# A change to a kernel

A Trainium2 kernel in raw Bass. Each change is traced through the code before it is run; then its result is given, and at the end why.

## The inputs

From the reference program:

~~~python
D_MODEL = 1024
BATCH = 1
SEQ = 256
DEPTH = 2
HEAD_DIM = 64
ROPE_THETA = 10000.0
RET_HEADS = 4
RET_DK = 64
RET_DV = 64
RET_CHUNK = 128
SWA_Q_HEADS = 6
SWA_KV_HEADS = 2
SWA_WINDOW = 128
SWA_BLOCK = 128
MLA_HEADS = 6
MLA_Q_RANK = 384
MLA_KV_RANK = 256
MLA_NOPE = 64
MLA_ROPE = 32
MLA_V = 64
MLA_BLOCK = 128
RET_W = RET_HEADS * RET_DV
SWA_W = SWA_Q_HEADS * HEAD_DIM
MLA_W = MLA_HEADS * MLA_V
D_MIX = RET_W + SWA_W + MLA_W
IN_SIZES = (
    RET_HEADS * RET_DK,
    RET_HEADS * RET_DK,
    RET_W,
    RET_W,
    SWA_Q_HEADS * HEAD_DIM,
    SWA_KV_HEADS * HEAD_DIM,
    SWA_KV_HEADS * HEAD_DIM,
    MLA_Q_RANK,
    MLA_KV_RANK,
    MLA_ROPE,
)
IN_COLS = sum(IN_SIZES)
N_EXPERTS = 16
N_GROUPS = 4
EXPERTS_PER_GROUP = N_EXPERTS // N_GROUPS
TOP_K = 2
D_EXPERT = 256
DEEPNORM_ALPHA = (2 * DEPTH) ** 0.25
DEEPNORM_BETA = (8 * DEPTH) ** -0.25
LN_EPS = 1e-5
RMS_EPS = 1e-6
NEG_INF = -1e30
DEPTH_2 = 1
N_ATTN_HEADS = 8
ATTN_WIDTH = N_ATTN_HEADS * HEAD_DIM
def setup_inputs(seed=0):
    out = dict(first_inputs(seed))
    for name, value in second_inputs(seed + 1).items():
        if name != "x":
            out[name + "_2"] = value
    return out
def setup_inputs(seed=0):
    import zlib
    import numpy as np
    out = dict(_drawn_inputs(seed))
    spreads = {}
    factors = {'ret_gn_w': 8.0,
     'swa_sinks': 8.0,
     'mla_q_norm_w': 5.343,
     'mla_kv_norm_w': 5.265,
     'norm1_g_2': 4.31,
     'conv_b_2': 6.33,
     'b_rg_2': 38.221,
     'b_ig_2': 32.626,
     'q_norm_g_2': 8.0,
     'k_norm_g_2': 8.0,
     'norm2_g_2': 9.439}
    for name, (base, spread) in spreads.items():
        noise = np.random.default_rng([zlib.crc32(name.encode()), seed]).standard_normal(out[name].shape)
        drawn = base * np.exp(spread * noise) if base else spread * noise
        out[name] = __import__('jax').numpy.asarray(drawn.astype(out[name].dtype))
    for name, factor in factors.items():
        out[name] = (out[name] * factor).astype(out[name].dtype)
    return out
~~~

## The kernel

This version passes the check below. Parts that the changes do not touch are left out, as marked.

~~~python
from contextlib import ExitStack
import numpy as np
import concourse.bass as bass
from concourse import mybir
P = 128
SEQ, D, NL = 256, 1024, 2
T = SEQ // P
KD = D // P
HD = 64
RET_H, SWA_H, SWA_KV, MLA_H = 4, 6, 2, 6
Q_RANK, KV_RANK, NOPE, ROPE_D, MLA_VD = 384, 256, 64, 32, 64
DQ = NOPE + ROPE_D
# ... lines 13 to 16 left out
ST_H, CONV, D_FF, LRU_W = 8, 4, 4096, 512
FF_CHUNK = 256
N_CHUNK = D_FF // FF_CHUNK
ST_GROUP = 4
# ... lines 21 to 40 left out
    ("mla_q0", 2), ("mla_q1", 1), ("mla_q2", 3),
    ("mla_k0", 6), ("mla_k1", 7), ("mla_k2", 5), ("mla_v0", 4), ("mla_v1", 0),
    ("mla_s1_0", 2), ("mla_s1_1", 1), ("mla_s1_2", 3), ("mla_s0_0", 6), ("mla_s0_1", 7),
    ("ret_s0", 5), ("ret_s1", 4), ("ret_s2", 0), ("ret_s3", 5),
    ("swa_pT0", 4), ("swa_pT1", 0), ("swa_pT2", 4), ("swa_pT3", 0), ("swa_pT4", 4), ("swa_pT5", 0),
    ("swa_o0", 6), ("swa_o1", 7), ("ret_o", 5), ("ret_oT", 4),
    ("mix0", 0), ("mix1", 1), ("mix2", 2), ("mix3", 3),
    ("mla_pT0", 6), ("mla_pT1", 4), ("mla_pT2", 6), ("mla_pT3", 4), ("mla_pT4", 6), ("mla_pT5", 4),
    ("mla_o0", 7), ("mla_o1", 5),
    ("x1T0", 6), ("x1T1", 7), ("x1T2", 5), ("x1T3", 4),
    ("router", 0), ("rank", 1),
    ("ga0", 2), ("ga1", 3), ("ga2", 5), ("ga3", 6), ("ga4", 1), ("ga5", 2), ("ga6", 3), ("ga7", 5),
    ("gb0", 6), ("gb1", 1), ("gb2", 2), ("gb3", 3), ("gb4", 5), ("gb5", 6), ("gb6", 1), ("gb7", 2),
    ("selT0", 4), ("selT1", 0), ("selT2", 7),
    ("gu0", 4), ("gu1", 0), ("hT", 1), ("sc", 5), ("sa0", 2), ("sa1", 3), ("sb0", 6), ("sb1", 7),
    ("y0", 6), ("y1", 7), ("y2", 5), ("y3", 4),
]
FINAL_JOBS = [
    ("n1T0", 0), ("n1T1", 1), ("n1T2", 2), ("n1T3", 3),
    ("q0", 6), ("q1", 7), ("k0", 5), ("k1", 4),
    ("ssq0", 0), ("ssq1", 1), ("ssq2", 2), ("ssq3", 3),
    ("xl0", 0), ("z0", 6), ("z1", 7), ("z2", 5), ("z3", 4), ("xl1", 1), ("gl0", 2),
# ... lines 63 to 69 stand in the diff
    ("m0", 0), ("m1", 1), ("m2", 2), ("m3", 3),
    ("ff0", 6), ("ff1", 7),
]
UNIT_JOBS = ("lat0", "lat1", "lat2", "swa_v", "ret_q", "ret_k", "swa_q01", "swa_q2k")
UNIT_W = (256, 256, 192, 128, 256, 256, 256, 256, 256, 256)
UNITS_OF_SLOT = (4, 3, 3)
OUT_ORDER = (1, 2, 0, 3)
FIRST_PART, SECOND_PART = slice(0, KD // 2), slice(KD // 2, KD)
PROJ_PAIRS = (0, 512, 1536, 2048, 1024)
PROJ_JOBS = ("q0", "q1", "k0", "k1", "xl0", "xl1", "gl0", "gl1")
REPEATED = {"gu0": N_UNIT // 2, "gu1": N_UNIT // 2, "hT": N_UNIT, "sa0": 3, "sa1": 3,
            "ff0": N_CHUNK // 2, "ff1": N_CHUNK // 2}
N_PAIR, N_RAW = 4, 6
SMALL = N_SLOT - 1
STEPS = ([(slot, rank, j) for j in range(PER_GRP) for slot, rank in ((SMALL, 3), (0, 0), (1, 0))]
         + [(slot, rank, j) for slot, rank in ((2, 1), (3, 2)) for j in range(PER_GRP)])
LAST_STEP = {(rank, j): n for n, (_, rank, j) in enumerate(STEPS)}
LAST_RANK = STEPS[-1][1]
SLOT_JOBS = {0: (("sa0", "sa1"), 0), 1: (("sb0", "sb1"), 0), SMALL: (("sc",), 0), 2: (("sa0", "sa1"), 1), 3: (("sa0", "sa1"), 2)}
SMALL_RANK = 3
FIRST_BLOCK = 2
def split_schedule():
# ... lines 92 to 156 left out
    for name, bank in jobs:
# ... lines 158 to 160 left out
def tables():
    pos = np.arange(SEQ, dtype=np.float32)
    row = np.arange(P)
    def rope_table(dim, first_row):
        half = dim // 2
        inv = (10000.0 ** (-np.arange(0, dim, 2, dtype=np.float32) / np.float32(dim))).astype(np.float32)
        ang = (pos[None, :] * inv[(row - first_row) % half][:, None]).astype(np.float32)
        sign = np.where((row - first_row) % dim < half, -1.0, 1.0)[:, None]
# ... lines 169 to 208 left out
class Link:
    def __init__(self, eng, sem, start=0):
        self.eng, self.sem, self.start, self.n = eng, sem, start, 0
    def note(self, ins):
        ins.then_inc(self.sem, 1)
        self.n += 1
    def __call__(self, ins):
        self.note(ins)
        self.eng.wait_ge(self.sem, self.start + self.n)
def build(nc, a, out):
    ctx = ExitStack()
    with ctx:
# ... lines 221 to 233 left out
        LNB = sb("LNB", [P, 2, D])
        WA = region("WA", [P, 9472])
        WE = region("WE", [P, 12480])
        WB = region("WB", [P, KD * D])
# ... lines 238 to 327 left out
        st_qT, st_kT, st_v = ar.take(4, SEQ), ar.take(4, SEQ), ar.take(T, 512)
# ... lines 329 to 331 left out
        xn = LNB[:, :, :]
# ... lines 333 to 338 left out
        stS = tb("decay").rearrange("p (h c) -> p h c", h=ST_GROUP)
# ... lines 340 to 379 left out
        def free(name, l, m=0):
            bank, n = count_of(name, l)
            return psum_read[bank], n + m + 1
        def full(name, l, m=0):
            bank, n = count_of(name, l)
            return psum_full[bank], n + m + 1
        def read(name, l, m=0):
            bank, n = count_of(name, l)
            return psum_read[bank], n + m + 2
        def bank(name):
            return psum[(in_layer if name in in_layer else in_final)[name][0]]
        def made(name):
            return psum_full[(in_layer if name in in_layer else in_final)[name][0]], 1
        def took(name):
            return psum_read[(in_layer if name in in_layer else in_final)[name][0]], 1
        ident_in, tab_in, router_in, final_in, bd_in = (sem(n) for n in ("ident_in", "tab_in", "router_in", "final_in", "bd_in"))
        wout2_in = sem("wout2_in")
# ... lines 397 to 429 left out
        dve_moe, dve_fin, act_fin = sem("dve_moe"), sem("dve_fin"), sem("act_fin")
        proj_in = [sem(f"proj_in{s}") for s in range(2)]
        proj_high, proj_low = ([sem(f"proj_{n}{s}") for s in range(3)] for n in ("high", "low"))
        rms_rooted, rms_rows = sem("rms_rooted"), sem("rms_rows")
# ... lines 434 to 447 left out
        def unit(m):
            return m + 1
# ... lines 450 to 488 left out
        def _(sp):
            for t in range(T):
                sp.dma_start(X[:, t, :], a["x"][0, t * P:(t + 1) * P, :]).then_inc(x_in[t], 16)
            for l in range(NL):
                w = a["w_in"][bass.ds(l, 1)].rearrange("o (p k) n -> p (o k) n", k=KD)
                sp.wait_ge(raw_free, l + 1)
                for half, landed in enumerate((raw0_in, raw0b_in)):
                    part = slice(half * KD // 2, (half + 1) * KD // 2)
# ... lines 497 to 531 left out
                        dst = raw[b % N_RAW].rearrange("p (k n) -> p k n", k=KD // 2)
                    sp.dma_start(dst, src).then_inc(blk_in[b % N_RAW], 16)
                sp.wait_ge(x1_ready, (l + 1) * T)
                sp.dma_start(LNB[:, 0, :], a["ln2_g"][bass.ds(l, 1)].rearrange("o n -> (o n)").partition_broadcast(P)).then_inc(ln2_in, 16)
                sp.dma_start(LNB[:, 1, :], a["ln2_b"][bass.ds(l, 1)].rearrange("o n -> (o n)").partition_broadcast(P)).then_inc(ln2_in, 16)
                group_of = {}
                sp.wait_ge(order_ready, l + 1)
                for b in BLOCKS:
                    rank = BLOCK_KIND[b][1]
                    if rank not in group_of:
                        group_of[rank] = sp.value_load(ranked_group[0:1, rank:rank + 1], min_val=0, max_val=N_GRP - 1)
                    load_block(b)
            w2 = a["w_in_2"][0].rearrange("(p k) n -> p k n", k=KD)
            for p, col in enumerate(PROJ_PAIRS):
                if p < 2:
                    sp.wait_ge(*rested(BLOCK_AT["BD"[p], LAST_RANK, PER_GRP - 1], NL - 1))
                else:
                    u = 2 * p - 3
                    sp.wait_ge(proj_low[u % 3], u // 3 + 1)
                s = proj_slot(2 * p)
                sp.dma_start(w_gu[s], w2[:, :, col:col + 512]).then_inc(proj_in[s], 16)
            wo = a["w_out_2"][0].rearrange("(c p) n -> p c n", p=P)
# ... lines 554 to 560 stand in the diff
                    :, :, bass.ds(c * FF_CHUNK, FF_CHUNK)]).then_inc(up_in[s], 16)
            def load_ff_down(c, s):
                sp.dma_start(w_dn[s], a["w_down_2"][0].rearrange("(g c p) n -> g p c n", c=2, p=P)[
                    bass.ds(c, 1)].rearrange("g p c n -> p (g c) n")).then_inc(down_in[s], 16)
            for s in range(2):
                load_up(s, s)
                load_ff_down(s, s)
            def next_ff_up(m, s):
                sp.wait_ge(low_made[s], unit(m - 1))
                load_up(2 * m + s, s)
            def next_ff_down(m, s):
                sp.wait_ge(low_made[2 + s], unit(m - 1))
                load_ff_down(2 * m + s, s)
            for s in range(2):
                next_ff_up(1, s)
            with sp.Fori(1, N_CHUNK // 2 - 1) as m:
                for s in range(2):
                    next_ff_up(m + 1, s)
                    next_ff_down(m, s)
            for s in range(2):
                next_ff_down(N_CHUNK // 2 - 1, s)
            o = out.rearrange("o (t p) d -> p (o t) d", p=P)
# ... lines 583 to 588 left out
        def _(pool):
# ... lines 590 to 631 left out
            with nc.allow_non_contiguous_dma(reason="small vectors"):
                for n, name in enumerate(("w_rg_2", "w_ig_2")):
                    for half in range(2):
                        pool.dma_start(w_bd[half * HD:(half + 1) * HD, n, :, half * HD:(half + 1) * HD],
                                       a[name][0].rearrange("(c h) i o -> h i c o", h=2)[half]).then_inc(bd_in, 16)
# ... lines 637 to 651 left out
            def mask_soft(h):
                pool.wait_ge(soft, h + 1)
                v = stS[:, h % ST_GROUP, :].rearrange("p (b c) -> p b c", c=P)[:, 0:3:2, :]
# ... lines 655 to 659 left out
            for h in range(ST_GROUP):
                mask_soft(h)
            for h in range(ST_GROUP):
                mask_weights(h)
            for h in range(ST_GROUP, ST_H):
                mask_soft(h)
            for h in range(ST_GROUP, ST_H):
                mask_weights(h)
        @block.scalar
        def _(act):
# ... lines 670 to 683 left out
            def high_up(slot, raw):
                nc.scalar.copy(WH_up[slot], raw).then_inc(high_made[slot], 1)
            def high_down(slot, s, loaded, n):
                act.wait_ge(loaded[s], n * 16)
                nc.scalar.copy(WH_dn[slot], w_dn[s]).then_inc(high_made[slot], 1)
            def high_proj(u):
# ... lines 690 to 698 left out
                nc.scalar.copy(PH[u % 3][:, :, :], raw_proj(u)).then_inc(proj_high[u % 3], 1)
# ... lines 700 to 711 left out
            def first_part_high(l):
                act.wait_ge(raw0_in, (l + 1) * 16)
                nc.scalar.copy(QH[0][:, FIRST_PART, 0:256], w_gate[0][:, FIRST_PART, :]).then_inc(first_high, 1)
            def second_part_high(l):
                act.wait_ge(raw0b_in, (l + 1) * 16)
                nc.scalar.copy(QH[0][:, SECOND_PART, 0:256], w_gate[0][:, SECOND_PART, :]).then_inc(unit_high[0], 1)
            for l in range(NL):
                def high_unit(u):
# ... lines 720 to 727 left out
                    for rows, cols, raw in unit_parts(u):
                        ins = nc.scalar.copy(as_raw(QH[u % 3][:, rows, cols], raw), raw)
                    ins.then_inc(unit_high[u % 3], 1)
                def high_block(*key):
# ... lines 732 to 736 left out
                    nc.scalar.copy(BH[pair_of(b)][:, :], raw[b % N_RAW]).then_inc(blk_high[pair_of(b)], 1)
                def high_x(n):
                    act.wait_ge(*full(f"xT{n}", l))
                    nc.scalar.copy(XTH[:, 2 * n:2 * n + 2, :], bank(f"xT{n}")[:, :]).then_inc(xt_high, 1)
# ... lines 741 to 759 left out
                nc.scalar.copy(swa_v, bank("swa_v")[:, 0:T * P]).then_inc(*took("swa_v"))
                high_unit(6)
                act.wait_ge(*full("ret_q", l))
                nc.scalar.copy(ret_qT, bank("ret_q")[:, :]).then_inc(*took("ret_q"))
                high_unit(7)
                act.wait_ge(*full("ret_k", l))
                nc.scalar.copy(ret_kT, bank("ret_k")[:, :]).then_inc(*took("ret_k"))
# ... lines 767 to 769 left out
                if l == 0:
                    nc.scalar.copy(before_r[:, :], tb("before"))
                    nc.scalar.copy(ones_r[:, :], ones).then_inc(counts_in, 1)
# ... lines 773 to 783 left out
                nc.scalar.copy(swa_kT, bank("swa_q2k")[:, SEQ:2 * SEQ]).then_inc(*took("swa_q2k"))
                for t in range(T):
                    act.wait_ge(*full(f"ret_vg{t}", l))
                    nc.scalar.copy(ret_v[:, t, :], bank(f"ret_vg{t}")[:, 0:256])
                    nc.scalar.activation(ret_g[:, t, :], bank(f"ret_vg{t}")[:, 256:512], ACT.Silu).then_inc(*took(f"ret_vg{t}"))
                act.wait_ge(*full("mla_kr", l))
                nc.scalar.copy(mla_kT[turn, :, :], spread(bank("mla_kr")[turn, 0:SEQ], 1, [P - NOPE, MLA_H, SEQ])).then_inc(*took("mla_kr"))
                exp_and_ln()
                softmax_exp("swa", l, swa_p1, swa_p0, 1.0)
                for n in range(3):
                    act.wait_ge(*full(f"mla_k{n}", l))
                    nc.scalar.copy(mla_kT[0:NOPE, 2 * n:2 * n + 2, :], bank(f"mla_k{n}")[0:NOPE, :]).then_inc(*took(f"mla_k{n}"))
                for t in range(T):
                    act.wait_ge(*full(f"mla_v{t}", l))
                    nc.scalar.copy(mla_v[:, t, :], bank(f"mla_v{t}")[:, 0:MLA_H * MLA_VD]).then_inc(*took(f"mla_v{t}"))
                act.wait_ge(ret_roped, (l + 1) * 2)
                act.wait_ge(wout_in, (l + 1) * 4 * 16)
                def high_out(c):
                    part = slice(2 * c, 2 * c + 2)
                    nc.scalar.copy(OUT_H[:, part, :], out_raw.rearrange("p (c n) -> p c n", c=KD)[:, part, :]).then_inc(out_high, 1)
                for c in OUT_ORDER[:3]:
                    high_out(c)
                for h in range(0, 6, 2):
                    act.wait_ge(*full(f"swa_pT{h}", l))
                    nc.scalar.copy(swa_pT[:, h, :], bank(f"swa_pT{h}")[:, 0:3 * P]).then_inc(*took(f"swa_pT{h}"))
                act.wait_ge(*full("swa_o0", l))
                nc.scalar.copy(ATT_H[:, 2:4, :], bank("swa_o0")[:, :]).then_inc(att_high, 1)
                act.wait_ge(*full("swa_o1", l))
                nc.scalar.copy(ATT_H[:, 4, :], bank("swa_o1")[:, 0:SEQ]).then_inc(att_high, 1)
# ... lines 813 to 823 left out
                nc.scalar.copy(ATT_H[:, 0:2, :], bank("ret_oT")[:, :]).then_inc(att_high, 1)
                for h in range(0, 6, 2):
                    act.wait_ge(*full(f"mla_pT{h}", l))
                    nc.scalar.copy(mla_pT[:, h, :], bank(f"mla_pT{h}")[:, 0:3 * P]).then_inc(*took(f"mla_pT{h}"))
                act.wait_ge(*full("mla_o0", l))
                nc.scalar.copy(ATT_H[:, 5:7, :], bank("mla_o0")[:, :]).then_inc(att_high, 1)
                act.wait_ge(*full("mla_o1", l))
                nc.scalar.copy(ATT_H[:, 7, :], bank("mla_o1")[:, 0:SEQ]).then_inc(att_high, 1)
                deviations(l, 0)
                def high_rows(t):
                    act.wait_ge(x1_ready, l * T + t + 1)
                    nc.scalar.copy(X1H[:, t, :], X[:, t, :]).then_inc(rows_high, 1)
                def features_of(n):
                    act.wait_ge(*full(f"x1T{n}", l))
                    nc.scalar.copy(XT[:, 4 * (n % 2):4 * (n % 2) + 4, token(n // 2)], bank(f"x1T{n}")[:, :]).then_inc(*took(f"x1T{n}"))
# ... lines 839 to 844 left out
                def selection_T(n):
                    act.wait_ge(*full(f"selT{n}", l))
                    nc.scalar.copy(SELT[:, n * 512:(n + 1) * 512], bank(f"selT{n}")[:, :]).then_inc(*took(f"selT{n}"))
                for k in range(KD):
                    act.wait_ge(*full(f"ga{k}", l))
                    nc.scalar.copy(XSA[:, 0, k, :], bank(f"ga{k}")[:, 0:2 * P]).then_inc(gathered, 1)
                selection_T(0)
                for k in range(KD):
                    act.wait_ge(*full(f"gb{k}", l))
                    nc.scalar.copy(XSC[:, k, :], bank(f"gb{k}")[:, 2 * P:2 * P + SMALL_W]).then_inc(small_gathered, 1)
                    nc.scalar.copy(XSB[:, :, 0, k, :], bank(f"gb{k}")[:, 0:2 * P].rearrange("p (g q) -> p g q", g=2)).then_inc(gathered, 1)
# ... lines 856 to 863 left out
                def hidden_high(n):
                    act.wait_ge(*full("hT", l, n))
                    if STEPS[n][0] == SMALL:
                        nc.scalar.copy(small_hid[n % 2], bank("hT")[:, 0:P]).then_inc(*took("hT"))
                    else:
                        nc.scalar.copy(HTH[n % 2][:, :], bank("hT")[:, 0:2 * P]).then_inc(hid_high, 1)
                def slot_high(slot):
                    jobs, m = SLOT_JOBS[slot]
                    for half, job in enumerate(jobs):
                        act.wait_ge(*full(job, l, m))
                        dst = YC[:, 0, :] if slot == SMALL else Y[slot][:, 0, half * 512:(half + 1) * 512]
                        nc.scalar.copy(dst, bank(job)[:, :]).then_inc(y_high, 1)
# ... lines 876 to 897 left out
            link = Link(act, act_fin)
            def rms_rows_of(n):
                for t in range(T):
                    r, half = rss[:, t:t + 1], rss_half[:, t:t + 1]
# ... lines 902 to 905 left out
                    else:
                        act.wait_ge(*read(f"out{2 * t}", NL))
                        link(nc.scalar.activation(square_out[n][:, 0:512], X[:, t, 0:512], ACT.Square, scale=D ** -0.5, accum_out=half))
                        link(nc.scalar.activation(half, half, ACT.Identity, bias=tb("rms_eps")))
                        act.wait_ge(*read(f"out{2 * t + 1}", NL))
                        link(nc.scalar.activation(square_out[n][:, 0:512], X[:, t, 512:D], ACT.Square, scale=D ** -0.5, accum_out=r))
                        link(nc.scalar.activation(r, r, ACT.Ln, bias=half))
# ... lines 913 to 939 left out
            def recurrent_input(n):
# ... lines 941 to 945 left out
                nc.scalar.copy(xl_pad[:, 2 * n:2 * n + 2, CONV - 1:], bank(job)[:, :].rearrange("p (a b) -> p a b", b=SEQ)
                               ).then_inc(*took(job))
            def gate_input(n):
                act.wait_ge(*full(f"gl{n}", NL))
                nc.scalar.copy(glT[:, 2 * n:2 * n + 2, :], bank(f"gl{n}")[:, :]).then_inc(*took(f"gl{n}"))
            def copy_values(t):
                act.wait_ge(*full(f"v{t}", NL))
                nc.scalar.copy(st_v[:, t, :], bank(f"v{t}")[:, :]).then_inc(*took(f"v{t}"))
# ... lines 954 to 969 left out
            softplus_rests(range(ST_GROUP))
            recurrent_input(1)
            high_proj(8)
            act.wait_ge(*read("k1", NL))
            gate_input(0)
            high_proj(9)
            for h in range(ST_GROUP):
                weight_part(h)
            softplus_rests(range(ST_GROUP, ST_H))
            gate_input(1)
            for n, (dst, b) in enumerate(((rgT, brg), (igT, big))):
                for c in range(4):
                    name = ("rg0", "rg1", "ig0", "ig1")[2 * n + c // 2]
                    if c % 2 == 0:
                        act.wait_ge(*full(name, NL))
                    ins = nc.scalar.activation(dst[:, c, :], bank(name)[:, (c % 2) * SEQ:(c % 2 + 1) * SEQ], ACT.Tanh,
                                               scale=0.5, bias=b[:, c:c + 1])
                    if c % 2 == 1:
                        ins.then_inc(*took(name))
            act.wait_ge(lru_la, 1)
            nc.scalar.activation(lruA, rgT, ACT.Exp)
            nc.scalar.activation(lruT, rgT, ACT.Tanh, scale=-1.0).then_inc(lru_at, 1)
            act.wait_ge(gel_in, 1)
            nc.scalar.activation(gel, gel, ACT.Tanh, scale=float(np.sqrt(2.0 / np.pi))).then_inc(gel_t, 1)
# ... lines 994 to 1002 stand in the diff
            exp_and_ln()
            def high_chunk(s, n):
                act.wait_ge(up_in[s], n * 16)
                high_up(s, w_gate[s])
            act.wait_ge(lru_mix, 1)
            high_down(2, 0, down_in, 1)
            high_chunk(0, 1)
            high_chunk(1, 1)
            rms_rows_of(1)
            high_features("n2T", n2g)
            def chunk_step(m, s, first=False, more_up=True, more_down=True):
                c = 2 * m + s
                if not first:
                    act.wait_ge(hid_ready, hidden(c - 2))
                act.wait_ge(*full(f"ff{s}", NL, m))
                nc.scalar.activation(sig[s], bank(f"ff{s}")[:, :], ACT.Relu).then_inc(relu_done, 1)
                if more_up:
                    high_chunk(s, m + 2)
                if more_down:
                    if not first:
                        act.wait_ge(ff_used, c)
                    high_down(3 - s, 1 - s, down_in, m + s + 1)
            chunk_step(0, 0, first=True)
            with act.Fori(1, N_CHUNK // 2 - 1) as m:
                chunk_step(m - 1, 1)
                chunk_step(m, 0)
            chunk_step(N_CHUNK // 2 - 2, 1)
            chunk_step(N_CHUNK // 2 - 1, 0, more_up=False)
            chunk_step(N_CHUNK // 2 - 1, 1, more_up=False, more_down=False)
        @block.tensor
        def _(pe):
            def product(dst, pairs, first=True, last=True):
                for n, (lhsT, rhs) in enumerate(pairs):
                    ins = nc.tensor.matmul(dst, lhsT, rhs, start=first and n == 0, stop=last and n == len(pairs) - 1)
                return ins
# ... lines 1038 to 1047 left out
            def split_product(dst, slot, cols):
                parts = split_features(slot, cols)
                for k in range(KD):
                    ins = product(dst, parts[3 * k:3 * k + 3], k == 0, k == KD - 1)
# ... lines 1052 to 1065 left out
            def split_down(slot, n, s, names, l, first, last):
# ... lines 1067 to 1072 left out
                ins = product(bank(names[n])[:, :], parts, first, last)
# ... lines 1074 to 1080 left out
            def transpose_rows(prefix, src, l, ready, n_ready, spare, n_warm):
                for t in range(T):
                    keep_warm(spare, l, n_warm[t])
                    pe.wait_ge(ready, n_ready + (t + 1))
                    for n in range(4):
                        name = f"{prefix}{n}"
                        if t == 0:
                            pe.wait_ge(*free(name, l))
                        for k in (2 * n, 2 * n + 1):
                            c = (k % 2) * SEQ + t * P
                            ins = nc.tensor.transpose(bank(name)[:, c:c + P], src[:, t, k:D:KD], ident)
                        if t == T - 1:
                            ins.then_inc(*made(name))
            def tile_of(name, n, w=SEQ):
                return bank(name)[:, n * w:(n + 1) * w]
# ... lines 1096 to 1102 left out
            def weighted_values(dst, v0, v1, pT):
                nc.tensor.matmul(dst, v0, pT[:, 0:2 * P], start=True, stop=False)
                return nc.tensor.matmul(dst[:, P:2 * P], v1, pT[:, 2 * P:3 * P], start=False, stop=True)
# ... lines 1106 to 1108 left out
            def scores(name, kq, l):
                for n in range(3):
                    job = f"{name}_s1_{n}"
                    pe.wait_ge(*free(job, l))
                    for h in (2 * n, 2 * n + 1):
# ... lines 1114 to 1117 left out
                        ins = nc.tensor.matmul(tile_of(job, h % 2), qT[:, P:2 * P], kT, start=True, stop=True)
                    ins.then_inc(*made(job))
                for n, heads in enumerate((range(4), range(4, 6))):
                    job = f"{name}_s0_{n}"
                    pe.wait_ge(*free(job, l))
                    for h in heads:
# ... lines 1124 to 1127 left out
                        ins = nc.tensor.matmul(tile_of(job, h % 4, P), qT[:, 0:P], kT[:, 0:P], start=True, stop=True)
                    ins.then_inc(*made(job))
            pe.wait_ge(ident_in, 16)
            for l in range(NL):
                transpose_rows("xT", X, l, x_ready, l * T, "lat0", (10, 6) if l else (0, 0))
                def split_tile(dst, u, c0):
                    for k in range(KD):
                        high, low = (w[u % 3][:, k, c0:c0 + P] for w in (QH, QL))
                        ins = product(dst, [(high, XTH[:, k, :]), (high, XTL[:, k, :]), (low, XTH[:, k, :])], k == 0, k == KD - 1)
                    return ins
                def split_rows(dst, u, t, w):
                    high, low = (q[u % 3][:, :, 0:w] for q in (QH, QL))
                    return product(dst, [pair for k in range(KD) for pair in (
# ... lines 1141 to 1155 left out
                def project(u):
# ... lines 1157 to 1160 left out
                    if u:
                        split_tile(tile_of(job, 0), u, 0)
                    else:
                        first_product(tile_of(job, 0), QH[0][:, :, 0:P], QL[0][:, :, 0:P], rows_high, first_unit_low,
                                      lambda n: pe.wait_ge(*read(f"xT{n}", l)))
                    split_tile(tile_of(job, 1), u, HD if job == "lat2" else P).then_inc(*made(job))
# ... lines 1167 to 1172 left out
                for t in range(T):
                    ins = split_rows(tile_of("swa_v", t, P), 3, t, P)
# ... lines 1175 to 1180 left out
                product(tile_of("lat_ssq", 0), [(ones, lat_sq[:, c, :]) for c in range(3)])
                product(tile_of("lat_ssq", 1), [(ones, lat_sq[:, c, :]) for c in (3, 4)]).then_inc(*made("lat_ssq"))
                project(6)
                project(7)
                for t in range(T):
                    pe.wait_ge(*free(f"ret_vg{t}", l))
                    for u in (8, 9):
                        unit_ready(u)
                        ins = split_rows(tile_of(f"ret_vg{t}", u - 8), u, t, 256)
# ... lines 1190 to 1205 left out
                for n in range(3):
                    pe.wait_ge(*free(f"mla_q{n}", l))
                    pe.wait_ge(*read("lat2", l))
                    for h in (2 * n, 2 * n + 1):
                        ins = product(tile_of(f"mla_q{n}", h % 2), [(w_uq[:, c, h, :], lat_n[:, c, :]) for c in range(3)])
                    ins.then_inc(*made(f"mla_q{n}"))
                for n in range(3):
                    pe.wait_ge(*free(f"mla_k{n}", l))
                    for h in (2 * n, 2 * n + 1):
                        ins = product(tile_of(f"mla_k{n}", h % 2)[0:NOPE], [
                            (w_ukv[:, c, h * P:h * P + NOPE], lat_n[:, 3 + c, :]) for c in range(2)])
                    ins.then_inc(*made(f"mla_k{n}"))
                for t in range(T):
                    pe.wait_ge(*free(f"mla_v{t}", l))
                    product(bank(f"mla_v{t}")[:, 0:384].rearrange("p (h d) -> p h d", d=MLA_VD), [
# ... lines 1221 to 1232 left out
                def attend(name, pT, value):
                    for h in range(6):
# ... lines 1235 to 1238 left out
                        dst = tile_of(job, (h // 2) % 2)[(h % 2) * HD:(h % 2 + 1) * HD, :]
# ... lines 1240 to 1255 left out
                def mix_part(n, chunks, first, last, heads_low=None):
                    cols = slice((n % 2) * 512, (n % 2 + 1) * 512)
                    product(bank(f"mix{n}")[:, :], [pair for k in chunks for pair in (
# ... lines 1259 to 1261 left out
                    return product(bank(f"mix{n}")[:, :], [(ATT_L[:, k, token(n // 2)], OUT_H[:, k, cols]) for k in chunks], False, last)
# ... lines 1263 to 1290 left out
                def features_of(t):
                    pe.wait_ge(x1_ready, l * T + t + 1)
                    for n in (2 * t, 2 * t + 1):
                        job = f"x1T{n}"
                        pe.wait_ge(*free(job, l))
                        for k in range(4):
                            ins = nc.tensor.transpose(tile_of(job, k, P), X[:, t, 4 * (n % 2) + k:D:KD], ident)
                        ins.then_inc(*made(job))
                def router_part(t, half):
                    pe.wait_ge(*read(f"x1T{2 * t + half}", l))
                    return product(tile_of("router", t, N_EXP), [(XT[:, k, token(t)], router[:, k, :])
                                                                 for k in range(4 * half, 4 * half + 4)], half == 0, half == 1)
# ... lines 1303 to 1308 left out
                for half in range(2):
                    ins = router_part(1, half)
# ... lines 1311 to 1324 left out
                def gather(dst, k, cols):
                    return product(dst, [pair for t in range(T) for pair in (
                        (X1H[:, t, k * P:(k + 1) * P], SEL[:, t, cols]), (X1L[:, t, k * P:(k + 1) * P], SEL[:, t, cols]))])
                def selection_T(n, block, i):
                    return nc.tensor.transpose(tile_of(f"selT{n}", block, P), SEL[:, i % 2, (i // 2) * P:(i // 2 + 1) * P].bitcast(F32), ident)
                def slot_gates(g):
                    at = 2 * P + g * PER_GRP
                    return product(bank("selT2")[:, at:at + PER_GRP], [
# ... lines 1333 to 1355 left out
                def unit_up(n):
# ... lines 1357 to 1362 left out
                    for part, kind in enumerate("AB"):
# ... lines 1364 to 1370 left out
                        for k in range(KD // 2):
# ... lines 1372 to 1379 left out
                            else:
                                xh, xl = (XSA[:, x, kk, slot * P:(slot + 1) * P] if slot < 2 else XSB[:, slot - 2, x, kk, :]
                                          for x in range(2))
                                ins = product(bank(job)[:, :], [(xh, high[:, k, :]), (xh, low[:, k, :]), (xl, high[:, k, :])], first, end)
# ... lines 1384 to 1386 left out
                def hidden_T(n):
                    pe.wait_ge(*free("hT", l, n))
                    pe.wait_ge(*read(f"gu{n % 2}", l, n // 2))
                    for c in range(1 if STEPS[n][0] == SMALL else 2):
                        ins = nc.tensor.transpose(tile_of("hT", c, P), hsig[n % 2][:, c * P:(c + 1) * P], ident)
                    ins.then_inc(*made("hT"))
                def unit_down(n):
# ... lines 1394 to 1401 left out
                    if slot == SMALL:
                        rows = raw[b % N_RAW].rearrange("p (c h n) -> p c h n", c=2, h=2)
                        for c in range(2):
                            for half in range(2):
                                ins = nc.tensor.matmul(bank("sc")[half * HD:(half + 1) * HD, :], small_hid[n % 2][:, c * HD:(c + 1) * HD],
                                                       rows[:, c, half], start=first and c == 0, stop=end and c == 1)
                        if end:
                            ins.then_inc(*made("sc"))
                    else:
                        high, low = (w[pair_of(b)][:, :].rearrange("p (c n) -> p c n", c=2) for w in (BH, BL))
                        for half, job in enumerate(jobs):
                            cols, parts = slice(half * 512, (half + 1) * 512), []
# ... lines 1414 to 1416 left out
                            ins = product(bank(job)[:, :], parts, first, end)
# ... lines 1418 to 1421 left out
                def scatter(n, slots, first=False, last=False):
                    t, half = n // 2, n % 2
                    pairs = []
                    for g in slots:
                        to = SELT[:, g * SEQ + t * P:g * SEQ + (t + 1) * P]
                        if g == SMALL:
                            part = slice(half * HD, (half + 1) * HD)
                            pairs += [(to[part, :], YC[part, x, :]) for x in range(2)]
                        else:
                            pairs += [(to, Y[g][:, x, half * 512:(half + 1) * 512]) for x in range(2)]
                    ins = product(bank(f"y{n}")[:, :], pairs, first, last)
# ... lines 1433 to 1466 left out
            transpose_rows("n1T", xn, l, rms_rows, 0, "q0", (18, 2))
# ... lines 1468 to 1472 left out
            def project(u):
# ... lines 1474 to 1479 left out
                for c in range(2):
                    if u == 0 and c == 0:
                        first_product(tile_of(job, 0), PH[0][:, :, 0:P], PL[0][:, :, 0:P], lambda n: rows_high(0, n),
                                      lambda k: unit_ready(0) if k == 0 else None, lambda n: pe.wait_ge(*read(f"n1T{n}", l)))
                        continue
                    for k in range(KD):
                        high, low = (w[u % 3][:, k, c * P:(c + 1) * P] for w in (PH, PL))
                        ins = product(tile_of(job, c), [(high, XTH[:, k, :]), (high, XTL[:, k, :]), (low, XTH[:, k, :])],
                                      k == 0, k == KD - 1)
                ins.then_inc(*made(job))
            def gates():
                pe.wait_ge(bd_in, 64)
                pe.wait_ge(conv_done, 2)
                for n, pre in enumerate(("rg", "ig")):
                    for c in range(4):
                        job = f"{pre}{c // 2}"
                        if c % 2 == 0:
                            pe.wait_ge(*free(job, l))
                        ins = nc.tensor.matmul(tile_of(job, c % 2), w_bd[:, n, c, :], conv_u[:, c, :], start=True, stop=True)
                        if c % 2 == 1:
                            ins.then_inc(*made(job))
            def head_sums(n):
                pe.wait_ge(*free(f"ssq{n}", l))
                pe.wait_ge(qk_squared, n + 1)
# ... lines 1504 to 1516 stand in the diff
                key_major_scores(bank(job), st_kT[part, h // 2, :], st_qT[part, h // 2, :]).then_inc(*made(job))
            def suffix_of(h):
                job = f"sfx{h}"
                pe.wait_ge(*free(job, l))
                pe.wait_ge(masked_sp, h + 1)
                later, s = tb("later"), stS[:, h % ST_GROUP, :]
                nc.tensor.matmul(bank(job)[:, 0:2 * P], later, s[:, 0:2 * P], start=True, stop=False)
                nc.tensor.matmul(bank(job)[:, P:2 * P], ones, s[:, 2 * P:3 * P], start=False, stop=True)
                nc.tensor.matmul(bank(job)[:, 2 * P:3 * P], later, s[:, 2 * P:3 * P], start=True, stop=True
                                 ).then_inc(*made(job))
            def out_part(n, chunks, first, last):
                ins = product(bank(f"out{n}")[:, :], [
                    ((XT if k < 4 else lruH)[:, k % 4, token(n // 2)], w_out[:, k, (n % 2) * 512:(n % 2 + 1) * 512])
                    for k in chunks], first, last)
                if last:
                    ins.then_inc(*made(f"out{n}"))
            for u in range(4):
                project(u)
            for n in range(4):
                head_sums(n)
            project(4)
            for name in ("q0", "q1", "k0", "k1"):
                pe.wait_ge(*read(name, l))
            for h in range(ST_GROUP):
                z_of(h)
            project(5)
            project(6)
            for h in range(ST_GROUP):
                suffix_of(h)
            for h in range(ST_GROUP, ST_H):
                z_of(h)
            project(7)
            gates()
            values(0)
# ... lines 1551 to 1559 stand in the diff
                pe.wait_ge(w_masked, h + 1)
                dst = tile_of(job, (h // 2) % 2)[(h % 2) * HD:(h % 2 + 1) * HD, :]
# ... lines 1562 to 1578 stand in the diff
                pe.wait_ge(*free(f"ff{s}", l, m))
                for c in range(2):
                    ins = split_product(tile_of(f"ff{s}", c), s, slice(c * P, (c + 1) * P))
                ins.then_inc(*made(f"ff{s}"))
            def first_chunk_up():
                pe.wait_ge(high_made[0], unit(0))
                pe.wait_ge(*free("ff0", l))
                first_product(tile_of("ff0", 0), WH_up[0][:, :, 0:P], WL_up[0][:, :, 0:P], lambda n: rows_high(1, n),
                              lambda k: pe.wait_ge(low_made[0], unit(0)) if k == 0 else None, lambda n: pe.wait_ge(*read(f"n2T{n}", l)))
                split_product(tile_of("ff0", 1), 0, slice(P, 2 * P)).then_inc(*made("ff0"))
            def chunk_down(m, s, first=False, last=False):
                pe.wait_ge(low_made[2 + s], unit(m))
                pe.wait_ge(hid_ready, hidden(2 * m + s))
                for n in range(4):
                    ins = split_down(2 + s, n, s, ("m0", "m1", "m2", "m3"), l, first, last)
                if not last:
                    ins.then_inc(ff_used, 1)
            first_chunk_up()
            chunk_up(0, 1)
            chunk_down(0, 0, first=True)
            with pe.Fori(1, N_CHUNK // 2) as m:
                chunk_up(m, 0)
# ... lines 1601 to 1603 left out
            chunk_down(N_CHUNK // 2 - 1, 1, last=True)
        @block.vector
        def _(dve):
            v = nc.vector
            def layer_norm(l, link, which, jobs, loaded, done, between=None):
                base = l * 4 + (which - 1) * T
                def add(n):
                    job, t, half = jobs[n], n // 2, n % 2
                    part = X[:, t, half * 512:(half + 1) * 512]
                    dve.wait_ge(*full(job, l))
                    v.scalar_tensor_tensor(part, part, ALPHA, bank(job)[:, :], ALU.mult, ALU.add,
                                           accum_out=row_sum[:, t, half:half + 1]).then_inc(*took(job))
                def mean(t):
                    for half in range(2):
                        dve.wait_ge(*read(jobs[2 * t + half], l))
# ... lines 1619 to 1693 left out
            def low_down(slot, s, n):
                dve.wait_ge(high_made[slot], n)
                v.tensor_tensor(WL_dn[slot], w_dn[s], WH_dn[slot].bitcast(F32), ALU.subtract).then_inc(low_made[slot], 1)
# ... lines 1697 to 1707 left out
            for l in range(NL):
                link = Link(dve, dve_link, l * DVE_LINKS)
# ... lines 1710 to 1793 left out
                for half in range(2):
                    at = N_GRP * P + half * SMALL_W
# ... lines 1796 to 1887 left out
                def slot_low(slot):
# ... lines 1889 to 1891 left out
                    for half, job in enumerate(jobs):
                        dve.wait_ge(y_high, l * (2 * N_SLOT - 1) + n + half + 1)
                        y = YC[:, :, :] if slot == SMALL else Y[slot][:, :, half * 512:(half + 1) * 512]
# ... lines 1895 to 1917 left out
            link = Link(dve, dve_fin)
            def scale_rows(n, between=None):
                for t in range(T):
                    dve.wait_ge(rms_rooted, n * T + t + 1)
                    v.tensor_scalar(xn[:, t, :], X[:, t, :], rss[:, t:t + 1], None, ALU.mult).then_inc(rms_rows, 1)
                    if between and t == 0:
                        between()
# ... lines 1925 to 1938 left out
            scale_rows(0, constants)
# ... lines 1940 to 1969 left out
            def soft_parts(h):
                z = bank(f"z{h}")[:, 0:3 * P]
                dve.wait_ge(log1pd, h + 1)
                v.scalar_tensor_tensor(stS[:, h % ST_GROUP, :], z, 0.0, stW[:, h, :], ALU.max, ALU.add).then_inc(soft, 1)
# ... lines 1974 to 1982 left out
            for h in range(ST_GROUP):
                soft_parts(h)
            low_proj(8)
            for h in range(ST_GROUP):
# ... lines 1987 to 1989 left out
            for h in range(ST_GROUP, ST_H):
# ... lines 1991 to 2002 left out
            dve.wait_ge(*read("ig1", l))
            v.scalar_tensor_tensor(igT, igT, 1.0, conv_u, ALU.add, ALU.mult)
            for h in range(ST_GROUP, ST_H):
                log_weights(h)
            dve.wait_ge(lru_at, 1)
            link(v.tensor_tensor(rgT, lruA, lruA, ALU.mult))
            v.scalar_tensor_tensor(lruT, rgT, 1.0, lruT, ALU.add, ALU.mult).then_inc(lru_m2, 1)
            dve.wait_ge(gel_t, 1)
            link(v.tensor_scalar(gel, gel, 0.5, 0.5, ALU.mult, ALU.add))
            link(v.tensor_tensor(gel, gel, glT, ALU.mult))
            dve.wait_ge(lru_sq, 1)
            link(v.scalar_tensor_tensor(igT, igT, 0.5, lruT, ALU.mult, ALU.mult))
            for c in range(4):
                ins = v.tensor_tensor_scan(lruH[:, c, :], lruA[:, c, :], igT[:, c, :], 0.0, ALU.mult, ALU.add)
            link(ins)
            v.tensor_tensor(lruH, lruH, gel, ALU.mult).then_inc(lru_mix, 1)
            def add_rows(prefix, tiles=range(4)):
                for n in tiles:
                    job, part = f"{prefix}{n}", X[:, n // 2, (n % 2) * 512:(n % 2 + 1) * 512]
                    dve.wait_ge(*full(job, l))
                    v.tensor_tensor(part, part, bank(job)[:, :], ALU.add).then_inc(*took(job))
# ... lines 2024 to 2041 stand in the diff
            mlp = Link(dve, dve_moe, 2 * (N_CHUNK // 2 - 1))
            for s in range(2):
                chunk_step(mlp, N_CHUNK // 2 - 1, s, more_up=False)
            add_rows("m")
    return nc
INPUTS = ["x", "w_in", "ret_gn_w", "swa_sinks", "mla_q_norm_w", "mla_kv_norm_w", "mla_w_uq", "mla_w_ukv", "w_out",
          "ln1_g", "ln1_b", "router_w", "router_bias", "exp_w_gate_up", "exp_w_down", "ln2_g", "ln2_b", "norm1_g_2",
          "w_in_2", "conv_w_2", "conv_b_2", "w_rg_2", "b_rg_2", "w_ig_2", "b_ig_2", "lru_lambda_2", "q_norm_g_2",
          "k_norm_g_2", "w_out_2", "norm2_g_2", "w_up_2", "w_down_2"]
def kernel(**inputs):
    import concourse.bacc as bacc
    from concourse.bass_utils import run_bass_kernel_spmd
    nc = bacc.Bacc("TRN2", target_bir_lowering=False, num_devices=1)
    arrays = {f"in_{n}": np.ascontiguousarray(inputs[n]) for n in INPUTS}
    arrays["in_tables"] = np.ascontiguousarray(np.concatenate(list(tables().values()), axis=1).astype(np.float32))
    aps = {n[3:]: nc.dram_tensor(n, v.shape, mybir.dt.from_np(v.dtype), kind="ExternalInput").ap() for n, v in arrays.items()}
    out = nc.dram_tensor("out", (1, SEQ, D), F32, kind="ExternalOutput").ap()
    build(nc, aps, out)
    r = run_bass_kernel_spmd(nc, [arrays], core_ids=[0])
    return r.results[0]["out"]
~~~

## The check

Each version is built for the chip and then run in the instruction-level simulator with its race detector on. The run must end, and the outputs must be finite and agree with the reference within bounds. A version can fail by a data race, a semaphore race, a deadlock, NaN or inf, wrong values, a read of memory that it has not written, or a refusal by the build. The simulator fills memory that was never written with NaN and refuses most reads of bytes that still belong to an earlier tile.

## Change 1, to the kernel above

~~~diff
--- before.py
+++ after.py
@@ -63,7 +63,7 @@
     ("sfx0", 3), ("sfx1", 0), ("sfx2", 1), ("sfx3", 2),
     ("z4", 6), ("z5", 7), ("z6", 5), ("z7", 4), ("gl1", 0),
     ("rg0", 1), ("rg1", 2), ("ig0", 3), ("ig1", 0), ("v0", 6),
-    ("sfx4", 7), ("sfx5", 5), ("sfx6", 4), ("sfx7", 7), ("v1", 1),
+    ("sfx4", 7), ("sfx5", 5), ("sfx6", 4), ("sfx7", 7), ("v1", 1), ("v1_rest", 5),
     ("att0", 2), ("att1", 3),
     ("out0", 0), ("out1", 1), ("out2", 6), ("out3", 4),
     ("n2T0", 2), ("n2T1", 3), ("n2T2", 7), ("n2T3", 5),
@@ -554,7 +554,7 @@
             sp.wait_ge(*full("gl1", NL))
             sp.dma_start(w_out[:, 0:4, :], wo[:, 0:4, :]).then_inc(wout_in, 16)
             sp.dma_start(w_out[:, 4:6, :], wo[:, 4:6, :]).then_inc(wout2_in, 16)
-            sp.wait_ge(*full("v1", NL))
+            sp.wait_ge(*full("v1_rest", NL))
             sp.dma_start(w_out[:, 6:KD, :], wo[:, 6:KD, :]).then_inc(wout2_in, 16)
             def load_up(c, s):
                 sp.dma_start(w_gu[s][:, :, 0:FF_CHUNK], a["w_up_2"][0].rearrange("(p k) n -> p k n", k=KD)[
@@ -994,9 +994,12 @@
             copy_values(0)
             for h in range(ST_GROUP, ST_H):
                 weight_part(h)
+            act.wait_ge(*full("v1", NL))
+            nc.scalar.copy(st_v[:, 1, 0:256], bank("v1")[:, 0:256]).then_inc(*took("v1"))
             act.wait_ge(lru_m2, 1)
             nc.scalar.activation(lruT, lruT, ACT.Sqrt).then_inc(lru_sq, 1)
-            copy_values(1)
+            act.wait_ge(*full("v1_rest", NL))
+            nc.scalar.copy(st_v[:, 1, 256:512], bank("v1_rest")[:, 0:256]).then_inc(*took("v1_rest"))
             for n in range(2):
                 act.wait_ge(*full(f"att{n}", NL))
                 nc.scalar.copy(XT[:, 2 * n:2 * n + 2, :], bank(f"att{n}")[:, :]).then_inc(*took(f"att{n}"))
@@ -1504,13 +1507,16 @@
                 nc.tensor.matmul(bank(f"ssq{n}")[:, :], tb("half_ones"), qk_sq[:, n, :], start=True, stop=True
                                  ).then_inc(*made(f"ssq{n}"))
             def values(t):
-                pe.wait_ge(*free(f"v{t}", l))
                 for u in (8, 9):
+                    job, half = ("v1_rest", 0) if (t, u) == (1, 9) else (f"v{t}", u - 8)
                     unit_ready(u)
-                    ins = product(tile_of(f"v{t}", u - 8), [pair for k in range(KD) for pair in (
+                    if half == 0:
+                        pe.wait_ge(*free(job, l))
+                    ins = product(tile_of(job, half), [pair for k in range(KD) for pair in (
                         (XTH[:, k, token(t)], PH[u % 3][:, k, :]), (XTH[:, k, token(t)], PL[u % 3][:, k, :]),
                         (XTL[:, k, token(t)], PH[u % 3][:, k, :]))])
-                ins.then_inc(*made(f"v{t}"))
+                    if t or u == 9:
+                        ins.then_inc(*made(job))
             def z_of(h):
                 job, part = f"z{h}", slice((h % 2) * HD, (h % 2 + 1) * HD)
                 pe.wait_ge(*free(job, l))
@@ -1551,9 +1557,11 @@
             for h in range(ST_GROUP, ST_H):
                 suffix_of(h)
             values(1)
-            for t in range(T):
-                pe.wait_ge(*read(f"v{t}", l))
+            pe.wait_ge(*read("v0", l))
+            pe.wait_ge(*read("v1", l))
             for h in range(ST_H):
+                if h == ST_GROUP:
+                    pe.wait_ge(*read("v1_rest", l))
                 job = f"att{h // 4}"
                 if h % 4 == 0:
                     pe.wait_ge(*free(job, l))
@@ -1562,17 +1570,20 @@
                 ins = weighted_values(dst, st_v[:, 0, h * HD:(h + 1) * HD], st_v[:, 1, h * HD:(h + 1) * HD], stW[:, h, :])
                 if h % 4 == 3:
                     ins.then_inc(*made(job))
-            pe.wait_ge(*read("att0", l))
-            pe.wait_ge(*read("att1", l))
             pe.wait_ge(wout_in, (4 * NL + 1) * 16)
             for n in range(4):
                 pe.wait_ge(*free(f"out{n}", l))
-                out_part(n, range(4), True, False)
+                if n == 0:
+                    pe.wait_ge(*read("att0", l))
+                out_part(n, range(2), True, False)
+                if n == 0:
+                    pe.wait_ge(*read("att1", l))
+                out_part(n, range(2, 4), False, False)
             pe.wait_ge(wout2_in, 2 * 16)
             pe.wait_ge(lru_mix, 1)
             for n in range(4):
                 out_part(n, range(4, KD), False, True)
-            transpose_rows("n2T", xn, l, rms_rows, T, "ff0", (6, 4))
+            transpose_rows("n2T", xn, l, rms_rows, T, "ff0", (0, 8))
             keep_warm("ff0", l, 2)
             def chunk_up(m, s):
                 pe.wait_ge(low_made[s], unit(m))
@@ -2024,18 +2035,23 @@
             dve.wait_ge(*full("att1", l))
             for s in range(2):
                 low_up(s, w_gate[s], unit(0))
-            add_rows("out")
-            scale_rows(1)
+            low_down(2, 0, unit(0))
+            add_rows("out", range(3))
+            scale_rows(1, lambda: add_rows("out", range(3, 4)))
             low_features("n2T", n2g, 1)
-            def chunk_step(mlp, m, s, more_up=True):
+            def chunk_step(mlp, m, s, more_up=True, more_down=True):
                 dve.wait_ge(relu_done, 2 * m + s + 1)
                 v.tensor_tensor(sig[s], sig[s], bank(f"ff{s}")[:, :], ALU.mult).then_inc(*took(f"ff{s}"))
                 dve.wait_ge(*read(f"ff{s}", l, m))
                 split_hidden(mlp, s)
                 if more_up:
                     low_up(s, w_gate[s], unit(m + 1))
-                low_down(2 + s, s, unit(m))
-            with dve.Fori(0, N_CHUNK // 2 - 1) as m:
+                if more_down:
+                    low_down(2 + s, s, unit(m))
+            mlp = Link(dve, dve_moe)
+            for s in range(2):
+                chunk_step(mlp, 0, s, more_down=s == 1)
+            with dve.Fori(1, N_CHUNK // 2 - 1) as m:
                 mlp = Link(dve, dve_moe, 2 * m)
                 for s in range(2):
                     chunk_step(mlp, m, s)
~~~

### Trace

1. The diff, hunk by hunk.
   - FINAL_JOBS gains `("v1_rest", 5)` after `("v1", 1)`.
   - SP waits on `full("v1_rest")` before loading `w_out[:, 6:KD]`.
   - Act copies `st_v[:, 1, 0:256]` from `v1` before `lru_m2`, and `st_v[:, 1, 256:512]` from `v1_rest` after the Sqrt.
   - PE `values(t)` moves the free wait and splits t=1 over banks 1 and 5.
   - The attend loop waits on `read("v1_rest")` at h=4.
   - The out products wait for att0, then att1, inside n=0, in two calls of two chunks.
   - `n_warm` goes from (6, 4) to (0, 8).
   - DVE issues `low_down(2, 0, unit(0))` earlier, adds `out3` between the two row scalings, and peels m=0 from the Fori.

2. Bank counts. Bank 5 in the final list now runs z2, z6, sfx5, v1_rest, n2T3 (after k0 and ssq-era users). PE issues `suffix_of(5)` before `values(1)` and n2T3 after it, so list order matches issue order. `free`, `full` and `read` derive their thresholds from `count_of`, and each new job has one `made` and one `took`, so n2T3's numbers rise by one with matching increments. The left-out counting loop is over `jobs`, so the new entry enters it.

3. Does `values` signal correctly? Trips:
   - (0,8): job v0, half 0, free wait, no increment.
   - (0,9): job v0, half 1, increment of `made("v0")`.
   - (1,8): job v1, half 0, free wait, increment.
   - (1,9): job v1_rest, half 0, free wait on bank 5, increment.

   Each job gets exactly one increment, on the last matmul of its product. Columns 256 to 511 of bank 1 are no longer written, and act reads only `[:, 0:256]`. Each product starts with `start=True`, and two of them in v0 are sequential in one bank, each finished before the next starts, which the Trainium skill on PSUM allows: a later `first_mm` clears bits, not data.

4. Is act's early wait on `v1` a cycle? Act stops on `full("v1")` before `lru_m2`. PE reaches (1,8) after `suffix_of(4..7)`, which needs `masked_sp`, fed by DVE `soft_parts`, and freed banks. sfx7 on bank 7 needs sfx4 read by DVE in `log_weights`. DVE runs `log_weights` for h=4 to 7 before its `lru_at` wait, and act issued `lru_at` before `weight_part`. Nothing before v1 on PE needs Sqrt. For v1_rest, bank 5 is freed by sfx5's reader, also before lru. So v1 and v1_rest are both made without Sqrt, and the chain ends.

5. Attend. h=0 to 3 read `st_v[:, 1, 0:256]`, covered by `read("v1")`; h=4 to 7 read columns 256 to 511, covered by the wait at h == ST_GROUP. `st_v[:, 0]` is covered by `read("v0")`. Act's copy of v1_rest follows `lru_m2`, which DVE gives before waiting on `lru_sq`, and does not need att. att0 is made at h=3, before PE stops for v1_rest; att1 comes later. Act waits att0 only after that copy. No cycle.

6. SP's load into `w_out[:, 6:KD]` used to follow the last projection read. That is now the product of (1,9), whose matmul carries `made("v1_rest")`; matmuls complete in program order by the Trainium skill on TensorE, so all readers of PH, PL, XTH and XTL by PE are done.

7. Out products. For n=0 the order is free(out0), read(att0), chunks 0 and 1 with `start` on the first, read(att1), chunks 2 and 3 with first False. XT chunks 0, 1 come from att0 and 2, 3 from att1. For n=1 to 3 both waits have passed already. Then chunks 4 to 7 with last True give `made`. Banks 0, 1, 6, 4 are distinct, so four open groups never share a zero region. out1 on bank 1 waits for v1's read, out2 on bank 6 for v0's.

8. The split add. Could scaling wait on rows not yet added? DVE adds out0, out1, out2, then waits `rms_rooted >= T + 1`. Act's t=0 needs `read("out0")` and `read("out1")`, both present. DVE scales row 0, then adds out3, then waits for T+2. Act's t=1 waits on `read("out2")`, then on `read("out3")`. Each has been issued first. The rms wait also orders the scaling's read of X after the adds, through act's waits.

9. Warm-up on bank 6. The count (0, ...) was already given for l=0 in `("lat0", (0, 0))`, so zero is a legal count. ff0's predecessor on bank 6 is out2. DVE has taken out2 before row 0 is scaled, and PE passes t=0's `rms_rows` wait before the eight t=1 warm matmuls, so bank 6 is clear whatever wait `keep_warm` holds. Out3 is on bank 4, so its concurrent add meets no PE write.

10. Peeled loop. m=0: s=0 skips low_down, s=1 does `low_down(3, 1, 1)`. The early call gave `low_made[2]` its first unit. The Fori from 1 to 6 has Links starting at 2, 4, ..., and the epilogue starts at 14. With the passing code's two link counts per m, the peeled Link from 0 ends at 2. At m=1, `low_down(2, 0, 2)` waits on act's second `high_down(2, ...)`, which comes in act's `chunk_step(0, 1)` after `ff_used >= 1`. So WL_dn[2] is rewritten only after PE's first chunk_down.

11. Can early `low_down(2, 0)` hang or read bad data? It waits `high_made[2] >= 1`. Act issues that copy after `lru_mix`, which DVE has given, and after `down_in[0] >= 16`; SP loads w_dn[0] after v1_rest, with no wait on DVE's later work. Source w_dn[0] is reloaded only after `low_made[2] >= 1`, by which time both readers are done. `chunk_down(0, 0)` still has its `hid_ready` wait.

12. What does WL_dn[2] overlay? It is now written while PE may still read XT, lruH and w_out, and before act's `square_out[1]` writes. The region lines are left out. DVE has passed `full("att1")`, so st_v and stW reads are complete, and the same point already hosts `low_up` into WL_up[0] and [1]; act's WH_dn[2] is likewise written before the out adds. No printed line shows an overlap.

13. Forecast: counts, banks and waits all close. The riskiest access is the early WL_dn[2] write: `full("att1")`, `lru_mix` and `high_made[2]` close what is printed, with an unprinted overlay the one residual risk, a data race. A pass is expected.

Verdict before the run: it passes the check (chance of passing: 75 in 100).

### Result

The version passed the check. It also gave the right result on a Trainium2 chip.

## Why change 1 passed

A near version failed with a data race:

~~~text
RaceCondition: Single-core race (core 0)
WRITE(WB) without proper synchronization with prior op READ(XTL_58) which is PE instruction #3796, but this WRITE is only synchronized with PE instructions through #3793. The current op is SDMA packets on HWDGE queue of SP (qSPDynamicHW) engines 0,1,2,3,4,5,6,7,8,9,10,11,12,13,14,15 (#143 on engine 0).
Prior Instruction I-6927 :  PE Matmult out=[dt.float32@bank5_set:[[512, 128], [1, 256]]] in=[dt.float32r@PH0_59_set:[[2048, 128], [1, 256]], dt.float32r@XTL_58_set+128:[[2048, 128], [1, 128]]] start_tensor_calc=False stop_tensor_calc=False tile_size=(128, 128) tile_position=(0, 0) 
[cut]
~~~

From that version to this one:

~~~diff
--- before.py
+++ after.py
@@ -555,5 +555,5 @@
             sp.dma_start(w_out[:, 0:4, :], wo[:, 0:4, :]).then_inc(wout_in, 16)
             sp.dma_start(w_out[:, 4:6, :], wo[:, 4:6, :]).then_inc(wout2_in, 16)
-            sp.wait_ge(*full("v1", NL))
+            sp.wait_ge(*full("v1_rest", NL))
             sp.dma_start(w_out[:, 6:KD, :], wo[:, 6:KD, :]).then_inc(wout2_in, 16)
             def load_up(c, s):
~~~

The easiest place to break was the last quarter of `w_out`, its chunks 6 and 7 of 8. The SP load `sp.dma_start(w_out[:, 6:KD, :], ...)` must follow every PE read of the projection inputs it overlays.

Once `values(1)` signals twice, `made("v1")` comes after u=8. The u=9 product still has to read `XTL` and `PH`. The line that keeps the load late enough is `sp.wait_ge(*full("v1_rest", NL))`, because `made("v1_rest")` sits on the last matmul of u=9.

The near version waited on `full("v1", NL)`. Its message shows a write to WB that is ordered only through PE instruction #3793, against a read of `XTL_58` by #3796. That matmul writes bank 5 (`v1_rest`) and reads `PH0_59` (9 % 3 = 0) and `XTL_58` at +128, which is `token(1)`.

For k=0 the pairs are (XTH, PH), (XTH, PL), (XTL, PH), so the first XTL read is the third matmul. 3793 + 3 = 3796, so #3793 is likely the last u=8 matmul. The writer is likely the `6:KD` load, as that wait is the only differing line.

The rule is that a signal covers only matmuls up to the one carrying it, which finish in program order (the Trainium skill on TensorE).

The trace in hindsight. The forecast was right. Step 6 decided it: it tied the `w_out` load to the last product of (1,9). The near version's message confirms that WB and `XTL` overlap, which no printed line shows.

Step 2 is false in "after k0 and ssq-era users": the `ssq` jobs use banks 0 to 3, so among the final jobs only `k0` precedes `z2` on bank 5. The conclusion does not depend on it.

Steps 2, 4 and 12 rested on left-out lines: the counting loop, the bodies of `log_weights` and `masked_sp`'s producers, and the region overlays. The clean simulator run settles the open overlay doubt of step 12 for its detector. The chip's right result is a separate observation of this version.

To carry over. When one completion signal is split in two, recheck every wait on the old signal that also released other memory, here `full("v1", NL)` before the `w_out` load, and see that it follows the last reader.
